# A change to a kernel

A Trainium2 kernel in Tile. Each change is traced through the code before it is run; then its result is given, and at the end why.

## The inputs

From the reference program:

~~~python
D_MODEL = 1024
BATCH = 1
SEQ = 512
DEPTH = 2
CTX_LEN = 256
GRID_W = 64
HEAD_DIM = 64
N_Q_HEADS = 8
N_KV_HEADS = 2
Q_PER_KV = N_Q_HEADS // N_KV_HEADS
ATTN_WIDTH = N_Q_HEADS * HEAD_DIM
KV_WIDTH = N_KV_HEADS * HEAD_DIM
WINDOW = 128
Q_BLOCK = 128
ROPE_BASE = 10000.0
ROPE_PAIRS_PER_AXIS = HEAD_DIM // 4
CONV_WIDTH = 256
CONV_K = 3
SSM_WIDTH = 256
SSM_GROUP = 16
SSM_GROUPS = SSM_WIDTH // SSM_GROUP
SSM_STATE = 64
MIX_WIDTH = ATTN_WIDTH + CONV_WIDTH + SSM_WIDTH
IN_WIDTH = ATTN_WIDTH + 2 * KV_WIDTH + 3 * CONV_WIDTH + SSM_WIDTH
D_FF = 4 * D_MODEL
N_MOD = 6
EPS = 1e-6
NEG_INF = -1e30
kernel_name = 'hybrid_dit_parallel_groups'
_drawn_inputs = setup_inputs
def setup_inputs(seed: int = 0) -> dict:
    key = jax.random.key(seed)
    ks = jax.random.split(key, 24)
    f32 = jnp.float32
    nrm = lambda k, shape, s: jax.random.normal(k, shape, f32) * s
    lam_im_base = jnp.pi * jnp.arange(SSM_STATE, dtype=f32)
    return {
        'x': nrm(ks[0], (BATCH, SEQ, D_MODEL), 1.0),
        'c': nrm(ks[1], (BATCH, D_MODEL), 1.0),
        'ctx': nrm(ks[2], (BATCH, CTX_LEN, D_MODEL), 1.0),
        'c_ctx': nrm(ks[3], (D_MODEL,), 1.0),
        'w_ada': nrm(ks[4], (DEPTH, D_MODEL, N_MOD * D_MODEL), 0.5 * D_MODEL ** -0.5),
        'b_ada': nrm(ks[5], (DEPTH, N_MOD * D_MODEL), 0.02),
        'norm_g': 1.0 + nrm(ks[6], (DEPTH, 4, D_MODEL), 0.02),
        'w_in': nrm(ks[7], (DEPTH, D_MODEL, IN_WIDTH), D_MODEL ** -0.5),
        'conv_w': nrm(ks[8], (DEPTH, CONV_K, CONV_WIDTH), CONV_K ** -0.5),
        'attn_sink': nrm(ks[9], (DEPTH, N_Q_HEADS), 0.5),
        'ssm_lam_re': -0.5 + nrm(ks[10], (DEPTH, 2, SSM_GROUPS, SSM_STATE), 0.01),
        'ssm_lam_im': lam_im_base + nrm(ks[11], (DEPTH, 2, SSM_GROUPS, SSM_STATE), 0.01),
        'ssm_log_dt': jax.random.uniform(ks[12], (DEPTH, 2, SSM_GROUPS), f32,
                                         minval=math.log(1e-3), maxval=math.log(1e-1)),
        'ssm_b_re': nrm(ks[13], (DEPTH, 2, SSM_GROUPS, SSM_STATE, SSM_GROUP), (2 * SSM_GROUP) ** -0.5),
        'ssm_b_im': nrm(ks[14], (DEPTH, 2, SSM_GROUPS, SSM_STATE, SSM_GROUP), (2 * SSM_GROUP) ** -0.5),
        'ssm_c_re': nrm(ks[15], (DEPTH, 2, SSM_GROUPS, SSM_GROUP, SSM_STATE), (2 * SSM_STATE) ** -0.5),
        'ssm_c_im': nrm(ks[16], (DEPTH, 2, SSM_GROUPS, SSM_GROUP, SSM_STATE), (2 * SSM_STATE) ** -0.5),
        'ssm_d': nrm(ks[17], (DEPTH, SSM_WIDTH), 1.0),
        'w_glu': nrm(ks[18], (DEPTH, SSM_WIDTH, SSM_WIDTH), SSM_WIDTH ** -0.5),
        'b_glu': nrm(ks[19], (DEPTH, SSM_WIDTH), 0.02),
        'w_out': nrm(ks[20], (DEPTH, MIX_WIDTH, D_MODEL), MIX_WIDTH ** -0.5),
        'w_mlp_in': nrm(ks[21], (DEPTH, D_MODEL, D_FF), D_MODEL ** -0.5),
        'w_mlp_out': nrm(ks[22], (DEPTH, D_FF, D_MODEL), D_FF ** -0.5),
    }
def setup_inputs(seed=0):
    import zlib
    import numpy as np
    out = dict(_drawn_inputs(seed))
    spreads = {}
    factors = {'norm_g': 2.816,
     'attn_sink': 64.0,
     'ssm_lam_re': 64.0,
     'ssm_lam_im': 34.744,
     'ssm_log_dt': 39.72,
     'ssm_b_re': 50.28,
     'ssm_b_im': 48.576,
     'ssm_c_re': 50.552,
     'ssm_c_im': 49.072,
     'b_glu': 64.0}
    for name, (base, spread) in spreads.items():
        noise = np.random.default_rng([zlib.crc32(name.encode()), seed]).standard_normal(out[name].shape)
        drawn = base * np.exp(spread * noise) if base else spread * noise
        out[name] = __import__('jax').numpy.asarray(drawn.astype(out[name].dtype))
    for name, factor in factors.items():
        out[name] = (out[name] * factor).astype(out[name].dtype)
    return out
~~~

## The kernel

This version passes the check below. Parts that the changes do not touch are left out, as marked.

~~~python
import numpy as np
from contextlib import ExitStack
import concourse.bass as bass
import concourse.tile as tile
from concourse import mybir
F32 = mybir.dt.float32
F32R = mybir.dt.float32r
BF16 = mybir.dt.bfloat16
I32 = mybir.dt.int32
AF = mybir.ActivationFunctionType
OP = mybir.AluOpType
AX = mybir.AxisListType
P = 128
D = 1024
NL = 512
NCX = 256
NT = NL + NCX
NEG = -1e30
MAGIC = 12582912.0
TS = 8
NCH = NT // TS
CCH = NCX // TS
LCH = NL // TS
def consts():
    ident = np.eye(P, dtype=np.float32)
# ... lines 26 to 31 left out
    ar, ac = row[:, None] * fr, col[:, None] * fr
# ... lines 33 to 36 left out
    mask = np.zeros((P, 9, P), np.float32)
# ... lines 38 to 43 left out
def ssm_params(E, a):
    nc, tc = E.nc, E.tc
    V = nc.vector
    cst = E.cst
    E.pw = cst.tile([P, 2, 32, 9], F32, name="ssm_pw")
    E.fz = cst.tile([P, 2, 32], F32, name="ssm_fz")
    E.w8 = cst.tile([P, 2, 32], F32, name="ssm_w8")
    E.r8 = cst.tile([P, 32], F32, name="ssm_r8")
    with tc.tile_pool(name="prm", bufs=1) as pool:
        cnt = [0]
        def new(dt=F32, shape=(P, 32)):
            cnt[0] += 1
            return pool.tile(list(shape), dt, name=f"prm{cnt[0]}")
# ... lines 57 to 60 left out
        def ts(x, s1, op0, s2=None, op1=None, o=None):
            o = new() if o is None else o
            if s2 is None:
                V.tensor_scalar(out=o, in0=x, scalar1=s1, scalar2=None, op0=op0)
            else:
                V.tensor_scalar(out=o, in0=x, scalar1=s1, scalar2=s2, op0=op0, op1=op1)
            return o
        def stt(x, s, y, op0, op1, o=None):
            o = new() if o is None else o
            V.scalar_tensor_tensor(out=o, in0=x, scalar=s, in1=y, op0=op0, op1=op1)
            return o
        def mul(x, y, o=None):
            return tt(x, y, OP.mult, o)
        def add(x, y, o=None):
# ... lines 75 to 102 left out
        def sincos(t):
# ... lines 104 to 134 left out
            ss = ts(bit(ni, 2), -1.0, OP.mult, 1.0, OP.add)
# ... lines 136 to 153 left out
        pt = E.pt('s')
# ... lines 155 to 166 left out
        nre = ts(pw[:, 0, :, 1], 1.0, OP.subtract)
        mx = tt(ts(lr, -1.0, OP.mult), lr, OP.max)
        mi = tt(ts(li, -1.0, OP.mult), li, OP.max)
        mx = tt(mx, mi, OP.max)
        rn = new()
        V.reciprocal(rn, mx)
        ar, ai = mul(lr, rn), mul(li, rn)
        den = add(mul(ar, ar), mul(ai, ai))
        V.reciprocal(den, den)
        den = mul(den, rn)
        nai = ts(ai, -1.0, OP.mult)
        cr, ci = new(), new()
        cmul(nre, pw[:, 1, :, 1], ar, nai, cr, ci, (P, 32))
        mul(cr, den, E.fz[:, 0])
        mul(ci, den, E.fz[:, 1])
        done = 1
# ... lines 183 to 193 left out
        for k in range(3):
            o_r, o_i = (E.w8[:, 0], E.w8[:, 1]) if k == 2 else (new(), new())
            cmul(ur, ui, ur, ui, o_r, o_i, (P, 32))
            ur, ui = o_r, o_i
def ssm_load(E, a, l):
    nc = E.nc
    S = Env()
# ... lines 201 to 203 left out
    for q, nm in enumerate(("ssm_b_re", "ssm_b_im")):
        for d in range(2):
            nc.scalar.dma_start(S.b[:, q, d * 8:(d + 1) * 8],
                                a[nm][l, d].rearrange("(a b) p j -> (b p) a j", b=2))
    for q, nm in enumerate(("ssm_c_re", "ssm_c_im")):
        for d in range(2):
            for k in range(8):
                nc.scalar.dma_start(craw[k * 16:(k + 1) * 16, q, d].rearrange("i (b p) -> i b p", b=2),
                                    a[nm][l, d, 2 * k:2 * k + 2].rearrange("b i p -> i b p"))
    S.c = E.mp.tile([P, 2, 2, P], F32, name="ssm_c", tag="ssm_c", bufs=1)
    pt = E.pt('s')
    for q in range(2):
        for d in range(2):
            nc.tensor.transpose(pt[:, (q * 2 + d) * P:(q * 2 + d + 1) * P], craw[:, q, d], E.ident)
# ... lines 218 to 220 left out
    lc = slice(l * 16, l * 16 + 16)
# ... lines 222 to 224 left out
    V = nc.vector
# ... lines 226 to 236 left out
    V.tensor_mul(S.dd, S.dd, bc(E.ident[:16, :16], 1, 16))
    return S
def ssm_mats(E, S, l, half):
    nc = E.nc
    V, G = nc.vector, nc.gpsimd
    U = {}
    cb = E.mp.tile([P, 2, 2, 4, 2, 16], F32, name="ssm_cb", tag="ssm_cb", bufs=1)
    G.memset(cb, 0.0)
    for g in range(2):
        sl = slice(g * 64, g * 64 + 64)
        for q in range(2):
            G.tensor_copy(cb[sl, q, :, :, g], S.c[sl, q, :, half * 64:half * 64 + 64].rearrange(
                "p d (a i) -> p d a i", i=16))
    for d in range(2):
# ... lines 251 to 253 left out
        cs = slice(c0, c0 + 4)
        bs = slice(b0, b0 + 4)
        u.cs = cs
        x = E.mp.tile([P, 2, 4, 8, 16], F32, name="ssm_x", tag="A4", bufs=2)
        sl = slice(0, 8) if d == 0 else slice(7, None, -1)
        pr, pi = bc(E.pw[:, 0, cs, sl], 3, 16), bc(E.pw[:, 1, cs, sl], 3, 16)
        br, bi = bc(S.bb[:, 0, bs], 2, 8), bc(S.bb[:, 1, bs], 2, 8)
        def cm(o_r, o_i, xr, xi, yr, yi, neg):
            t = E.mp.tile([P, 4, 8, 16], F32, name="ssm_m", tag="T3", bufs=2)
            V.tensor_mul(o_r, xr, yr)
# ... lines 264 to 270 stand in the diff
        u.x = x
        xt = E.mp.tile([P, 2, 4, P], F32, name="ssm_xt", tag="B4", bufs=3)
        for q in range(2):
            pt = E.pt('s')
            for k in range(4):
                nc.tensor.transpose(pt[:, k * P:(k + 1) * P], x[:, q, k].rearrange("p m j -> p (m j)"), E.ident)
            E.copy(xt[:, q].rearrange("p k c -> p (k c)"), pt)
        u.xt = xt
        tab = E.mp.tile([P, 2, 4, NCH], F32, name="ssm_tab", tag="ssm_tab", bufs=2)
        one, zero = (0, 0)
        tb = tab if d == 0 else tab[:, :, :, ::-1]
        G.memset(tb[:, 0, :, 0:1], 1.0)
        G.memset(tb[:, 1, :, 0:1], 0.0)
        wr, wi = E.w8[:, 0, cs], E.w8[:, 1, cs]
        m = 1
        while m < NCH:
            n = min(m, NCH - m)
            wrb, wib = bc(wr, 2, n), bc(wi, 2, n)
            t1 = E.mp.tile([P, 4, 64], F32, name="ssm_tt", tag="tt", bufs=2)[:, :, :n]
            t2 = E.mp.tile([P, 4, 64], F32, name="ssm_tt", tag="tt", bufs=2)[:, :, :n]
            ar, ai = tb[:, 0, :, 0:n], tb[:, 1, :, 0:n]
            o_r, o_i = tb[:, 0, :, m:m + n], tb[:, 1, :, m:m + n]
# ... lines 293 to 299 stand in the diff
            if m < NCH:
                nw = E.mp.tile([P, 4, 4], F32, name="ssm_w", tag="ssm_w", bufs=2)
                V.tensor_mul(nw[:, 2], wr, wr)
                V.tensor_mul(nw[:, 3], wi, wi)
                V.tensor_sub(nw[:, 0], nw[:, 2], nw[:, 3])
# ... lines 305 to 307 left out
    for d in range(2):
        pk = E.pt('s')
        for k in range(4):
            ok = pk[:, k * 32:(k + 1) * 32]
# ... lines 312 to 318 left out
            if d == 0:
# ... lines 320 to 322 left out
                nc.tensor.matmul(pk[:16, k * 32:(k + 1) * 32], yy[:, 0, k, 7], rr, start=False, stop=False,
                                 skip_group_check=True)
                nc.tensor.matmul(pk[:16, k * 32:(k + 1) * 32], yy[:, 1, k, 7], ri, start=False, stop=True,
                                 skip_group_check=True)
        ks = E.mp.tile([P, 8, 16], F32, name="ssm_k", tag="ssm_k", bufs=2)
        E.copy(ks.rearrange("p g i -> p (g i)"), pk[:, :P])
        if d == 0:
            V.tensor_add(ks[:16], ks[:16], S.dd[:, half * 8:half * 8 + 8])
        st = E.strips[l]
        gs = slice(half * 8, half * 8 + 8)
        for m in range(8 if d == 0 else 7):
            dx = 7 + m if d == 0 else m
            E.bdma(st[:, gs, dx, :], ks[m * 16:(m + 1) * 16])
    tm = E.mp.tile([P, 8, P], F32, name="ssm_tm", tag="ssm_tm", bufs=1)
    for m in range(8):
        E.bdma(tm[m * 16:(m + 1) * 16], E.strips[l][:, half * 8:half * 8 + 8, m:m + 8, :].rearrange(
            "j g t i -> j g (t i)"))
    return U, tm
def ssm_out_mat(E, S, u, half, d):
    nc = E.nc
    V, G = nc.vector, nc.gpsimd
    cs = u.cs
    sl = slice(1, 9) if d == 0 else slice(8, 0, -1)
    pr, pi = bc(E.pw[:, 0, cs, sl], 3, 16), bc(E.pw[:, 1, cs, sl], 3, 16)
    pn = slice(half * 64, half * 64 + 64)
    cr = bc(S.c[:, 0, d, pn].rearrange("p (a i) -> p a i", i=16), 2, 8)
    ci = bc(S.c[:, 1, d, pn].rearrange("p (a i) -> p a i", i=16), 2, 8)
    o = E.mp.tile([P, 2, 4, 8, 16], F32, name="ssm_o", tag="B4", bufs=3)
    t1 = E.mp.tile([P, 4, 8, 16], F32, name="ssm_m", tag="T3", bufs=2)
    t2 = E.mp.tile([P, 4, 8, 16], F32, name="ssm_m", tag="T3", bufs=2)
# ... lines 353 to 359 stand in the diff
def ssm_run(E, S, U, tm, u_t, l, half, y_d, lat_only):
    nc = E.nc
    V, G = nc.vector, nc.gpsimd
    sp = {}
    for d in range(2):
        u = U[d]
        c0 = 0 if d == 0 else CCH
        pd = [E.pt('s') for _ in range(2)]
        for q in range(2):
            for k in range(4):
                for g in range(2):
                    nc.tensor.matmul(pd[q][g * 64:g * 64 + 64, k * NCH:(k + 1) * NCH],
                                     u.xt[:, q, k, g * 64:g * 64 + 64],
                                     u_t[:, half * 8 + 2 * k + g, c0:c0 + NCH], start=True, stop=True)
        dr, di = (pd[q][:, :4 * NCH].rearrange("p (k c) -> p k c", k=4) for q in range(2))
        z = E.mp.tile([P, 2, 4, NCH], F32, name="ssm_z", tag="ssm_z", bufs=2)
        t = E.mp.tile([P, 2, 4, NCH], F32, name="ssm_zt", tag="T3", bufs=2)
# ... lines 377 to 381 left out
        G.tensor_add(z[:, 0], z[:, 0], t[:, 0])
        G.tensor_sub(z[:, 1], z[:, 1], t[:, 1])
        zo = E.mp.tile([P, 2, 4, NCH], F32, name="ssm_zo", tag="ssm_z", bufs=2)
        for q in range(2):
            for k in range(4):
                r8 = E.r8[:, u.cs.start + k:u.cs.start + k + 1].to_broadcast([P, NCH])
# ... lines 388 to 390 left out
                V.tensor_tensor_scan(o, r8, i, 0.0, OP.mult, OP.add)
        s = E.mp.tile([P, 2, 4, NCH + CCH], F32, name="ssm_s", tag="A4", bufs=2)
        t = E.mp.tile([P, 2, 4, NCH], F32, name="ssm_zt", tag="T3", bufs=2)
        n = NCH - 1
        if d == 0:
            zs, off = slice(0, n), 1
            G.memset(s[:, :, :, 0:1], 0.0)
        else:
            zs, off = slice(1, NCH), CCH
            G.memset(s[:, :, :, CCH + n:CCH + n + 1], 0.0)
        V.tensor_mul(s[:, 0, :, off:off + n], zo[:, 0, :, zs], tc_[:, :, zs])
        G.tensor_mul(t[:, 0, :, :n], zo[:, 1, :, zs], ts_[:, :, zs])
# ... lines 403 to 409 stand in the diff
        ssm_out_mat(E, S, u, half, d)
    lo = CCH if lat_only else 0
    n = NCH - lo
    for b in range(2):
        py = E.pt('s')
        for gg in range(4):
            k, g = gg, b
            g8 = 2 * k + g
            rows = slice(g * 64, g * 64 + 64)
            o = py[:, gg * n:(gg + 1) * n]
            nc.tensor.matmul(o, tm[:, g8], u_t[:, half * 8 + g8, lo:NCH], start=True, stop=False,
                             skip_group_check=True)
            for d in range(2):
                for q in range(2):
                    nc.tensor.matmul(o, U[d].o[rows, q, k].rearrange("p t i -> p (t i)"),
                                     sp[d][rows, q, k, lo:NCH], start=False, stop=d == 1 and q == 1,
                                     skip_group_check=True)
        py = py[:, :4 * n].rearrange("p (g c) -> p g c", g=4)
        y2 = E.mp.tile([P, 4, NCH], F32, name="ssm_y2", tag="ssm_y", bufs=2)[:, :, :n]
        gl = E.mp.tile([P, 4, NCH], F32, name="ssm_gl", tag="ssm_y", bufs=2)[:, :, :n]
        nc.scalar.activation(y2, py, AF.Square)
        V.tensor_scalar(out=y2, in0=y2, scalar1=0.044715, scalar2=1.0, op0=OP.mult, op1=OP.add)
        V.tensor_mul(y2, y2, py)
        nc.scalar.activation(y2, y2, AF.Tanh, scale=0.7978845608028654)
        V.scalar_tensor_tensor(out=gl, in0=y2, scalar=1.0, in1=py, op0=OP.add, op1=OP.mult)
        g0 = half * 8 + b
        for t in range(8):
            E.bdma(y_d[g0:g0 + 7:2, :, t, lo:NCH].rearrange("g i c -> i g c"), gl[t * 16:(t + 1) * 16])
def ssm_glu(E, pool, a, l, y_d, lat_only, put):
    nc = E.nc
    V = nc.vector
    lo = CCH if lat_only else 0
    n = NCH - lo
    wg = E.t2([P, 2, 256])
    nc.scalar.dma_start(wg, a["w_glu"][l].rearrange("(k p) c -> p k c", p=P))
# ... lines 445 to 466 stand in the diff
    E.bdma = lambda o, i: E.nc.sync.dma_start(o, i)
    E.pt = lambda tag: E.pp.tile([P, 1024 if tag == 'q' else 512], F32, name="ps_" + tag, tag=tag, bufs=E.pb[tag])
    E.f4 = lambda shape, dt=F32: E.f4p.tile(shape, dt, name="f4", tag="f4", bufs=E.nf4)
    E.t2 = lambda shape, dt=F32: E.sm.tile(shape, dt, name="t2", tag="t2", bufs=4)
    E.g4 = lambda shape, dt=F32: E.g4p.tile(shape, dt, name="g4", tag="g4", bufs=E.ng4)
# ... lines 472 to 496 stand in the diff
    shp = list(view.shape)
    raw = E.wp.tile(shp, F32, name="w_raw", tag="w_raw", bufs=E.nraw)
    nc.sync.dma_start(raw, view)
    hi = E.wp.tile(shp, F32R, name="w_hi", tag="w_hi", bufs=E.nhi)
    lo = E.wp.tile(shp, F32R, name="w_lo", tag="w_lo", bufs=E.nhi)
    n = shp[1] // 2
    for k in range(2):
        s = (slice(None), slice(k * n, (k + 1) * n))
        nc.scalar.copy(hi[s], raw[s])
        (nc.gpsimd if k in E.wpool else nc.vector).tensor_sub(lo[s], raw[s], hi[s].bitcast(F32))
    return hi, lo
# ... lines 508 to 511 left out
def sq_sum(E, x, acc):
    dump = E.sm.tile([P, D], BF16, name="dump", tag="dump", bufs=1)
    E.nc.scalar.activation(dump[:, :x.shape[1]], x, AF.Square, accum_out=acc)
def new_ss(E):
    return E.sm.tile([P, 2], F32, name="ss", tag="ss", bufs=12)
def rows_rstd(E, x):
    ss = new_ss(E)
    sq_sum(E, x, ss[:, 0:1])
    return rsqrt_mean(E, ss[:, 0:1])
class Cols:
    def __init__(self, E, alloc, n):
        per = 1024 // n
        self.per, self.n = per, n
        self.t = [[alloc([P, per, n], F32R) for _ in range(8 // per)] for _ in range(2)]
    def __call__(self, q, kc, ts=slice(None)):
        return self.t[q][kc // self.per][:, kc % self.per, ts]
def transpose_mod(E, xn, w, A, sh, dst, ts=slice(None)):
    nc = E.nc
    n = len(xn) * P
    for k in range(8):
        pt = E.pt('m')
        for i, x in enumerate(xn):
            nc.tensor.transpose(pt[:, i * P:(i + 1) * P], x[:, k * P:(k + 1) * P], E.ident)
        a_, s_ = A[:, w, k:k + 1], sh[:, w, k:k + 1]
        hi, lo = dst(0, k, ts), dst(1, k, ts)
        nc.scalar.activation(hi, pt[:, :n], AF.Identity, bias=s_, scale=a_)
        full = E.t2([P, 512])[:, :n]
        nc.vector.tensor_scalar(out=full, in0=pt[:, :n], scalar1=a_, scalar2=s_, op0=OP.mult, op1=OP.add)
        (nc.gpsimd if k % 2 else nc.vector).tensor_sub(lo, full, hi.bitcast(F32))
def ada_init(E, a):
    nc = E.nc
    E.cT = E.cst.tile([P, 8, 32], F32, name="cT")
    with E.tc.tile_pool(name="adai", bufs=1) as pool:
# ... lines 545 to 548 left out
        nc.scalar.activation(t, r, AF.Tanh, scale=0.5)
        nc.vector.tensor_scalar(out=t, in0=t, scalar1=0.5, scalar2=0.5, op0=OP.mult, op1=OP.add)
        nc.vector.tensor_mul(r, r, t)
        pt = E.pt('m')
        nc.tensor.transpose(pt[:, :16], r, E.ident[:16, :16])
# ... lines 554 to 556 left out
def ada_layer(E, a, l):
    M = Env()
    nc = E.nc
    M.mod = [E.cst.tile([P, 2, 16], F32, name=f"mod{l}{s}") for s in range(3)]
    M.A = [E.cst.tile([P, 2, 8], F32, name=f"A{l}{s}") for s in range(2)]
    M.gpre = E.cst.tile([P, 2, 8], F32, name=f"gpre{l}")
    for k in range(2):
# ... lines 564 to 574 stand in the diff
        for b in range(4):
            nc.tensor.matmul(pa[32 * b:32 * b + 32], E.cT[:, kc], raw[:, b * 512:(b + 1) * 512], start=kc == 0,
                             stop=kc == 7)
        yield
    rows = E.t2([P, 512])
    V.memset(rows, 0.0)
    for b in range(4):
        bv = a["b_ada"][l, s * 2048 + b * 512:s * 2048 + (b + 1) * 512].rearrange("(o c) -> o c", o=1)
        nc.sync.dma_start(rows[32 * b:32 * b + 2], bv.to_broadcast([2, 512]))
    V.tensor_add(rows, rows, pa)
    pt = E.pt('a')
    for q in range(4):
        nc.tensor.transpose(pt[:, q * P:(q + 1) * P], rows[:, q * P:(q + 1) * P], E.ident)
    pv = pt.rearrange("p (q b w) -> p q b w", q=4, b=4)
    for w in range(2):
        V.tensor_copy(M.mod[s][:, w].rearrange("p (b q) -> p q b", q=4), pv[:, :, :, w])
    if s != 1:
        k = 0 if s == 0 else 1
        o = 8 if s == 0 else 0
        V.scalar_tensor_tensor(out=M.A[k], in0=M.mod[s][:, :, o:o + 8], scalar=1.0, in1=bc(M.gpre[:, k], 1, 2),
                               op0=OP.add, op1=OP.mult)
    if s != 0:
        k = s - 1
        b0 = 0 if s == 1 else 2
        for b in range(2):
            r0 = 32 * (b0 + b)
            gp = E.t2([P, 512])
            gv = a["norm_g"][l, 1 + 2 * k, b * 512:(b + 1) * 512].rearrange("(o c) -> o c", o=1)
            nc.sync.dma_start(gp[r0:r0 + 2], gv.to_broadcast([2, 512]))
            V.tensor_mul(gp[r0:r0 + 2], gp[r0:r0 + 2], rows[r0:r0 + 2])
            nc.sync.dma_start(M.gd[k, :, b * 512:(b + 1) * 512], gp[r0:r0 + 2])
def load_gate(E, M, k, w):
# ... lines 607 to 675 stand in the diff
    C, S = E.rope[:, t, 0], E.rope[:, t, 1]
    sv = src.rearrange("p (h x) -> p h x", h=nh)
    ov = out.rearrange("p (h x) -> p h x", h=nh)
    V.tensor_mul(ov, sv, bc(C, 1, nh))
    tmp = E.p3([P, 512])
    s4 = src.rearrange("p (h a f n) -> p h a f n", h=nh, a=2, f=2)
    t4 = tmp[:, :nh * 64].rearrange("p (h a f n) -> p h a f n", h=nh, a=2, f=2)
    S4 = S.rearrange("p (a f n) -> p a f n", a=2, f=2)
    for f in range(2):
        V.tensor_mul(t4[:, :, :, f], s4[:, :, :, 1 - f], bc(S4[:, :, f], 1, nh))
    nc.gpsimd.tensor_add(out, out, tmp[:, :nh * 64])
def hybrid_kernel(tc, a, out):
    E = Env()
# ... lines 689 to 695 stand in the diff
        E.sm = ctx.enter_context(tc.tile_pool(name="sm", bufs=1))
        E.wp = ctx.enter_context(tc.tile_pool(name="wp", bufs=1))
        E.f4p = ctx.enter_context(tc.tile_pool(name="f4p", bufs=1))
        E.ident = E.cst.tile([P, P], F32, name="ident")
        nc.sync.dma_start(E.ident, a["k_ident"])
        E.strips = [tc.dram_tile([16, 16, 15, 16], F32, name=f"strips{l}") for l in range(2)]
        E.a, E.out = a, out
        E.h_in = [a["x"][0, t * P:(t + 1) * P] for t in range(4)] + [a["ctx"][0, t * P:(t + 1) * P] for t in range(2)]
        hd = tc.dram_tile([3, 6, P, D], F32, name="h_d")
        E.h_d = [[E.h_in[t] for t in range(6)]] + [[hd[k, t] for t in range(6)] for k in range(3)]
        E.Ms = [None, None]
# ... lines 707 to 712 left out
def psum_phase(E, name, **bufs):
    E.pb = bufs
    return E.tc.tile_pool(name="ps" + name, bufs=1, space=bass.MemoryType.PSUM, reuse_waits="tile")
def block(E, l, cols):
    tc, nc, a = E.tc, E.nc, E.a
    with psum_phase(E, f"w{l}", m=4, s=3, a=1) as E.pp, \
            tc.tile_pool(name=f"ssm{l}", bufs=1, reuse_waits="tile") as E.mp:
        if l == 0:
            cols = startup(E)
        st = phase_w(E, l, cols)
    with psum_phase(E, f"a{l}", m=2, t=2, q=2) as E.pp, \
            tc.tile_pool(name=f"att{l}", bufs=1, reuse_waits="tile") as E.ap:
        phase_a(E, l, cols, st)
    with psum_phase(E, f"m{l}", m=3, a=1, q=2) as E.pp, \
            tc.tile_pool(name=f"mlp{l}", bufs=1, reuse_waits="tile") as E.g4p:
        a2 = phase_post(E, l, st)
        return phase_mlp(E, l, a2)
def drain(gen):
    for _ in gen:
        pass
def startup(E):
    nc, a = E.nc, E.a
    V, G = nc.vector, nc.gpsimd
    E.Ms = [ada_layer(E, a, l) for l in range(2)]
    xs = {}
# ... lines 738 to 747 stand in the diff
def make_cols(E, M, k, xs, slot):
    sh = M.mod[0][:, :, 0:8] if k == 0 else M.mod[1][:, :, 8:16]
    c = Cols(E, E.f4, NCX)
    transpose_mod(E, [xs[4], xs[5]], 1, M.A[k], sh, c)
    L = Cols(E, E.f4, NL)
    transpose_mod(E, [xs[t] for t in range(4)], 0, M.A[k], sh, L)
    return L, c
def phase_w(E, l, cols):
    nc, a, tc = E.nc, E.a, E.tc
    V, G = nc.vector, nc.gpsimd
# ... lines 758 to 760 left out
    segs = ((NL, aL), (NCX, aC))
    y_d = tc.dram_tile([16, 16, 8, NCH], F32, name=f"y_d{l}")
    u_d = tc.dram_tile([16, 16, 8, P], F32, name=f"u_d{l}")
    def ada_steps():
        if l == 0:
            for s in (1, 2):
                yield from ada_slice(E, a, E.Ms[0], 0, s)
    ada = ada_steps()
    def step(n):
        for _ in range(n):
            next(ada, None)
    def w_in_block(c0):
        return wload(E, w_in[:, c0:c0 + 256].rearrange("(k p) c -> p k c", p=P))
    def proj_T(m, w, sg):
        n, A = segs[sg]
        pt = E.pt('m')[:, :n]
        ms = slice(m * P, (m + 1) * P)
        for kc in range(8):
            mm3(nc, pt, w[0][:, kc, ms], w[1][:, kc, ms], A(0, kc), A(1, kc), kc == 0, kc == 7)
        return pt
    cw = E.sm.tile([P, 3, 2], F32, name="cw", tag="cw", bufs=1)
# ... lines 782 to 785 left out
        E.S = ssm_load(E, a, 1)
    for m in range(2):
        us = E.mp.tile([P, 8, P], F32, name="us", tag="A4", bufs=2)
        for sg in (1, 0):
            v = proj_T(m, w, sg).rearrange("p (c t) -> p t c", t=8)
            if sg == 0:
                nc.scalar.copy(us[:, :, CCH:NCH], v)
            else:
                nc.scalar.copy(us[:, :, :CCH], v)
                V.tensor_copy(us[:, :, NCH:], v)
        E.bdma(u_d[m * 8:(m + 1) * 8].rearrange("g i t c -> (g i) t c"), us)
    for t in range(8):
        E.bdma(u_t[(7 - t) * 16:(8 - t) * 16], u_d[:, :, t, :].rearrange("g i c -> i g c"))
    zs, mC = {}, {}
    nsg = 2 if both else 1
    def conv(part, w):
        for m in range(2):
            if part == "cc":
                zs[m] = E.f4([P, 516 + NCX])
                G.memset(zs[m], 0.0)
            for sg in range(nsg):
                n = segs[sg][0]
                o = 514 if sg else 0
                pt = proj_T(m, w, sg)
                z = zs[m]
                if part == "cc":
                    nc.scalar.copy(z[:, o + 1:o + n + 1], pt)
                elif part == "cx":
                    V.tensor_mul(z[:, o + 1:o + n + 1], z[:, o + 1:o + n + 1], pt)
                    if sg == 0:
                        zs["y", m] = E.f4([P, NT])
                    y = zs["y", m][:, (NL if sg else 0):][:, :n]
                    V.tensor_scalar(out=y, in0=z[:, o:o + n], scalar1=cw[:, 0, m:m + 1], scalar2=None, op0=OP.mult)
                    for j in (1, 2):
                        V.scalar_tensor_tensor(out=y, in0=z[:, o + j:o + j + n], scalar=cw[:, j, m:m + 1], in1=y,
                                               op0=OP.mult, op1=OP.add)
                else:
                    if sg == 0:
                        mC[m] = [E.f4([P, NT], F32R) for _ in range(2)]
                    cs = slice(NL if sg else 0, (NL if sg else 0) + n)
                    y = zs["y", m][:, cs]
# ... lines 827 to 846 stand in the diff
def phase_a(E, l, cols, st):
    nc, a = E.nc, E.a
    V, G = nc.vector, nc.gpsimd
    both = l == 0
    nt = 6 if both else 4
    aL, aC = cols
    w_in = a["w_in"][l]
    E.mask = E.ap.tile([P, 9, P], F32, name="mask")
    E.rope = E.ap.tile([P, 4, 2, 64], F32, name="ropet")
    nc.sync.dma_start(E.mask, a["k_mask"])
    nc.sync.dma_start(E.rope, a["k_rope"])
    E.nsink = E.sm.tile([P, 8], F32, name="nsink", tag="nsink", bufs=1)
    sv = a["attn_sink"][l].rearrange("(o c) -> o c", o=1)
    nc.sync.dma_start(E.nsink, sv.to_broadcast([P, 8]))
    V.tensor_scalar(out=E.nsink, in0=E.nsink, scalar1=-1.0, scalar2=None, op0=OP.mult)
    wkv = wload(E, w_in[:, 512:768].rearrange("(k p) c -> p k c", p=P))
    kt = [E.ap.tile([P, 2, NT], F32R, name=f"kt{q}") for q in range(2)]
    vt = E.ap.tile([P, 6, P], F32, name="vt")
    def rows_proj(t, ws, n):
        A, j = (aL, t) if t < 4 else (aC, t - 4)
        pt = E.pt('m')[:, :n]
        kc = 0
        for wh, wl in ws:
            for k in range(wh.shape[1]):
                js = slice(j * P, (j + 1) * P)
                mm3(nc, pt, A(0, kc, js), A(1, kc, js), wh[:, k], wl[:, k], kc == 0, kc == 7)
                kc += 1
        return pt
    for grp in ((4, 5), (0, 1, 2, 3)):
        ks = []
        for t in grp:
            pt = rows_proj(t, [wkv], 256)
            nc.scalar.copy(vt[:, t], pt[:, P:])
            k = E.p3([P, 2, 2, 64])
            if t < 4:
                kr = E.p3([P, P])
                rope(E, kr, pt[:, :P], t, 2)
                G.tensor_copy(k, bc(kr.rearrange("p (h x) -> p h x", h=2), 2, 2))
            else:
                V.tensor_copy(k, bc(pt[:, :P].rearrange("p (h x) -> p h x", h=2), 2, 2))
            ks.append(k)
        for kv in range(2):
            pt = E.pt('t')
            n = len(grp) * P
            for i, k in enumerate(ks):
                nc.tensor.transpose(pt[:, i * P:(i + 1) * P], k[:, kv].rearrange("p e x -> p (e x)"), E.ident)
            ts = slice(0, NL) if len(grp) == 4 else slice(NL, NT)
            nc.scalar.copy(kt[0][:, kv, ts], pt[:, :n])
            V.tensor_sub(kt[1][:, kv, ts], pt[:, :n], kt[0][:, kv, ts].bitcast(F32))
    wq = [wload(E, w_in[k * 512:(k + 1) * 512, 0:512].rearrange("(k p) c -> p k c", p=P)) for k in range(2)]
# ... lines 897 to 904 stand in the diff
        else:
            nc.scalar.copy(q_all[t], pt)
    wo = [wload(E, a["w_out"][l, k * 512:(k + 1) * 512, 0:512].rearrange("(k p) c -> p k c", p=P)) for k in range(2)]
    mS = [[E.f4([P, NT], F32R) for _ in range(2)] for m in range(2)]
    st.mS = mS
    def put(m, th, sg, y, lo):
        f = E.p3([P, 4, NCH])[:, :, :sg.shape[2]]
        V.tensor_mul(f, sg, y)
        for c0, c1, cs in (((CCH, NCH, slice(0, NL)), (0, CCH, slice(NL, NT))) if both else ((0, LCH, slice(0, NL)),)):
            hv, lv = (mS[m][q][:, cs].rearrange("p (c t) -> p t c", t=8)[:, th * 4:th * 4 + 4] for q in range(2))
            nc.scalar.copy(hv, f[:, :, c0:c1])
            G.tensor_sub(lv, f[:, :, c0:c1], hv.bitcast(F32))
    ssm_glu(E, E.ap, a, l, st.y_d, not both, put)
    mAc = [E.f4([P, 4, NCX], F32R) for q in range(2)] if both else None
    mAl = [[E.f4([P, 2, NL], F32R) for kv in range(2)] for q in range(2)]
    st.mA = (mAl, mAc)
    def mix_cols(q, kc, t):
        if kc < 4:
            return mAl[q][kc // 2][:, kc % 2, t * P:(t + 1) * P] if t < 4 else mAc[q][:, kc, (t - 4) * P:(t - 3) * P]
        return (st.mC if kc < 6 else mS)[kc % 2][q][:, t * P:(t + 1) * P]
    def out_proj(t, w):
        pt = E.pt('m')
        for kc in range(8):
            wh, wl = w[kc // 4]
            mm3(nc, pt, mix_cols(0, kc, t), mix_cols(1, kc, t), wh[:, kc % 4], wl[:, kc % 4], kc == 0, kc == 7)
        return pt
    st.out_proj = out_proj
    st.m0, st.ss0 = {}, {}
    m0t = []
    def pass0(i):
        t = order[i]
        pt = out_proj(t, wo)
        if i % 2 == 0:
            m0t.append(E.f4([P, 2, 512]))
        st.m0[t] = m0t[-1][:, i % 2]
# ... lines 940 to 953 stand in the diff
    both = l == 0
    M = E.Ms[l]
    wo = [wload(E, a["w_out"][l, k * 512:(k + 1) * 512, 512:1024].rearrange("(k p) c -> p k c", p=P))
          for k in range(2)]
    gates = {}
    xs = {}
    sh = M.mod[1][:, :, 8:16]
    aC = aL = None
    if not both:
        aL = Cols(E, E.g4, NL)
    for i, t in enumerate(st.order):
        w = 0 if t < 4 else 1
        if w not in gates:
            gates[w] = load_gate(E, M, 0, w)
        h = E.g4([P, D])
        nc.sync.dma_start(h, E.h_d[2 * l][t])
        pt = st.out_proj(t, wo)
        sq_sum(E, pt, st.ss0[t][:, 1:2])
        ss = new_ss(E)
        V.tensor_add(ss[:, 0:1], st.ss0[t][:, 0:1], st.ss0[t][:, 1:2])
        r = rsqrt_mean(E, ss[:, 0:1])
        tt = E.g4([P, D])
        V.scalar_tensor_tensor(out=tt[:, 512:], in0=pt, scalar=r, in1=gates[w][:, 512:], op0=OP.mult, op1=OP.mult)
        V.scalar_tensor_tensor(out=tt[:, :512], in0=st.m0[t], scalar=r, in1=gates[w][:, :512], op0=OP.mult,
                               op1=OP.mult)
        G.tensor_add(h[:, :512], h[:, :512], tt[:, :512])
        V.tensor_add(h[:, 512:], h[:, 512:], tt[:, 512:])
        nc.sync.dma_start(E.h_d[2 * l + 1][t], h)
        r = rows_rstd(E, h)
        V.tensor_scalar(out=tt, in0=h, scalar1=r, scalar2=None, op0=OP.mult)
        xs[t] = tt
        if t == 5:
            aC = Cols(E, E.g4, NCX)
            transpose_mod(E, [xs[4], xs[5]], 1, M.A[1], sh, aC)
        if not both and t % 2 == 1:
            transpose_mod(E, [xs[t - 1], xs[t]], 0, M.A[1], sh, aL, slice((t - 1) * P, (t + 1) * P))
    if both:
        aL = Cols(E, E.f4, NL)
        transpose_mod(E, [xs[t] for t in range(4)], 0, M.A[1], sh, aL)
    return aL, aC
def phase_mlp(E, l, cols):
    nc, a = E.nc, E.a
    V, G = nc.vector, nc.gpsimd
    both = l == 0
    M = E.Ms[l]
# ... lines 999 to 1001 left out
    order = list(range(nt))
    facc = {}
    gates = {}
    xs = {}
    def ada_steps():
        if l == 0:
            for s in range(3):
                yield from ada_slice(E, a, E.Ms[1], 1, s)
    ada = ada_steps()
    def mlp1(h1, c, w, sg, part=None):
        n, A = (NL, aL) if sg == 0 else (NCX, aC)
        ts = part if part else slice(0, n)
        n = ts.stop - ts.start
        ms = slice((c % 2) * P, (c % 2 + 1) * P)
        pt = E.pt('m')[:, :n]
        for kc in range(8):
            mm3(nc, pt, w[0][:, kc, ms], w[1][:, kc, ms], A(0, kc, ts), A(1, kc, ts), kc == 0, kc == 7)
# ... lines 1019 to 1021 left out
        V.scalar_tensor_tensor(out=s, in0=pt, scalar=0.0, in1=r, op0=OP.max, op1=OP.mult)
        hi, lo = (h1[sg][q](c)[:, ts] for q in range(2))
        nc.scalar.copy(hi, s)
        V.tensor_sub(lo, s, hi.bitcast(F32))
    def h1_tiles():
        h1 = {}
        tl = [[E.f4([P, 2, NL], F32R) for _ in range(2)] for _ in range(2)]
        h1[0] = [lambda c, q=q: tl[q][c // 2][:, c % 2] for q in range(2)]
        if both:
            tcx = [E.f4([P, 4, NCX], F32R) for _ in range(2)]
            h1[1] = [lambda c, q=q: tcx[q][:, c] for q in range(2)]
        return h1
    for g in range(8):
# ... lines 1035 to 1042 left out
        def get2(k):
            r0 = g * 512 + k * 256
            ws.append(wload(E, w2[r0:r0 + 256].rearrange("(k p) c -> p k c", p=P)))
# ... lines 1046 to 1048 left out
        if g == 0:
            sgs = ((1, None), (0, None)) if both else ((0, slice(0, 256)), (0, slice(256, 512)))
            for sg, part in sgs:
                for c in range(4):
                    mlp1(h1, c, w[c // 2], sg, part)
# ... lines 1054 to 1062 left out
        for t in order:
# ... lines 1064 to 1067 left out
            pq = E.pt('q')
            if g == 7:
# ... lines 1070 to 1074 left out
                ss = new_ss(E)
# ... lines 1076 to 1104 left out
    drain(ada)
# ... lines 1106 to 1123 left out
~~~

## The check

Each version is built for the chip and then run in the instruction-level simulator with its race detector on. The run must end, and the outputs must be finite and agree with the reference within bounds. A version can fail by a data race, a semaphore race, a deadlock, NaN or inf, wrong values, a read of memory that it has not written, or a refusal by the build. The simulator fills memory that was never written with NaN and refuses most reads of bytes that still belong to an earlier tile. Tile gives a tile its slot at its first write; tiles of one tag take their slots in the order in which the code first writes them, while other ready work may be reordered; a deadlock over slots is found when the kernel is built. The race detector takes semaphore waits and drains, with what follows from them, as order. Queue order serves between TensorE's matmuls and transposes, except in the row-tile case below; on another engine it does not order a compute instruction's write after an earlier compute instruction's read, whatever the distance. It also counts as data races, when nothing orders them, two engines on one PSUM bank and 32-partition quadrant, reads included; two matmuls from different row tiles of one tiling mode into one bank and quadrant; and two Pool instructions in which different Q7 cores both read or both write the same 16 partitions, the cores being counted from each operand's start partition. A wait on an engine's compute instruction covers its earlier compute instructions. Most reads of SBUF or PSUM bytes last written under another tensor's name are refused, padding included.

## Change 1, to the kernel above

~~~diff
--- before.py
+++ after.py
@@ -264,7 +264,7 @@
             G.tensor_mul(t, xi, yi)
             V.tensor_sub(o_r, o_r, t)
             t = E.mp.tile([P, 4, 8, 16], F32, name="ssm_m", tag="T3", bufs=2)
-            V.tensor_mul(o_i, xr, yi)
+            G.tensor_mul(o_i, xr, yi)
             G.tensor_mul(t, xi, yr)
             V.tensor_add(o_i, o_i, t) if not neg else V.tensor_sub(o_i, t, o_i)
         cm(x[:, 0], x[:, 1], pr, pi, br, bi, False)
@@ -293,7 +293,7 @@
             V.tensor_mul(o_r, ar, wrb)
             G.tensor_mul(t1, ai, wib)
             V.tensor_sub(o_r, o_r, t1)
-            V.tensor_mul(o_i, ar, wib)
+            G.tensor_mul(o_i, ar, wib)
             G.tensor_mul(t2, ai, wrb)
             V.tensor_add(o_i, o_i, t2)
             m *= 2
@@ -353,7 +353,7 @@
     V.tensor_mul(o[:, 0], pr, cr)
     G.tensor_mul(t1, pi, ci)
     V.tensor_add(o[:, 0], o[:, 0], t1)
-    V.tensor_mul(o[:, 1], pr, ci)
+    G.tensor_mul(o[:, 1], pr, ci)
     G.tensor_mul(t2, pi, cr)
     V.tensor_sub(o[:, 1], o[:, 1], t2)
     u.o = o
@@ -403,7 +403,7 @@
         V.tensor_mul(s[:, 1, :, off:off + n], zo[:, 0, :, zs], ts_[:, :, zs])
         G.tensor_mul(t[:, 1, :, :n], zo[:, 1, :, zs], tc_[:, :, zs])
         V.tensor_sub(s[:, 0, :, off:off + n], s[:, 0, :, off:off + n], t[:, 0, :, :n])
-        V.tensor_add(s[:, 1, :, off:off + n], s[:, 1, :, off:off + n], t[:, 1, :, :n])
+        G.tensor_add(s[:, 1, :, off:off + n], s[:, 1, :, off:off + n], t[:, 1, :, :n])
         if d == 1 and not lat_only:
             G.tensor_copy(s[:, :, :, 0:CCH], s[:, :, :, NCH:NCH + CCH])
         sp[d] = s
@@ -445,22 +445,22 @@
     bg = pool.tile([P, 2], F32, name="glu_b", tag="glu_b", bufs=1)
     nc.scalar.dma_start(bg, a["b_glu"][l].rearrange("(k p) -> p k", p=P))
     V.tensor_scalar(out=bg, in0=bg, scalar1=0.5, scalar2=None, op0=OP.mult)
-    yc = []
-    for k in range(2):
-        y = pool.tile([P, 8, NCH], F32, name="glu_y", tag="p3", bufs=E.np3)
-        E.bdma(y[:, :, :n], y_d[k * 8:(k + 1) * 8, :, :, lo:NCH].rearrange("g i t c -> (g i) t c"))
-        yc.append(y)
-    for m in range(2):
-        for th in range(2):
+    for th in range(2):
+        tsl = slice(th * 4, th * 4 + 4)
+        yc = []
+        for k in range(2):
+            y = pool.tile([P, 4, NCH], F32, name="glu_y", tag="p3", bufs=E.np3)[:, :, :n]
+            E.bdma(y, y_d[k * 8:(k + 1) * 8, :, tsl, lo:NCH].rearrange("g i t c -> (g i) t c"))
+            yc.append(y)
+        for m in range(2):
             pz = E.pt('t')
             o = pz[:, :4 * n].rearrange("p (t c) -> p t c", t=4)
             for k in range(2):
-                nc.tensor.matmul(o, wg[:, k, m * P:(m + 1) * P], yc[k][:, th * 4:th * 4 + 4, :n], start=k == 0,
-                                 stop=k == 1)
+                nc.tensor.matmul(o, wg[:, k, m * P:(m + 1) * P], yc[k], start=k == 0, stop=k == 1)
             sg = pool.tile([P, 4, NCH], F32, name="glu_s", tag="p3", bufs=E.np3)[:, :, :n]
             nc.scalar.activation(sg, o, AF.Tanh, bias=bg[:, m:m + 1], scale=0.25)
             V.tensor_scalar(out=sg, in0=sg, scalar1=0.25, scalar2=0.25, op0=OP.mult, op1=OP.add)
-            put(m, th, sg, yc[m][:, th * 4:th * 4 + 4, :n], lo)
+            put(m, th, sg, yc[m], lo)
 def setup(E, tc, a):
     E.tc, E.nc = tc, tc.nc
     E.copy = lambda o, i: E.nc.scalar.copy(o, i)
@@ -472,25 +472,29 @@
     E.p3 = lambda shape, dt=F32: E.ap.tile(shape, dt, name="p3", tag="p3", bufs=E.np3)
 def rsqrt_mean(E, ss):
     V = E.nc.vector
-    def new(dt=F32):
-        return E.sm.tile([P, 1], dt, name="rs", tag="rs", bufs=24)
+    n = ss.shape[1]
     def ts(x, s1, op0, s2=None, op1=None, dt=F32):
-        o = new(dt)
+        o = E.sm.tile([P, 8], dt, name="rs", tag="rs", bufs=24)[:, :n]
         if s2 is None:
             V.tensor_scalar(out=o, in0=x, scalar1=s1, scalar2=None, op0=op0)
         else:
             V.tensor_scalar(out=o, in0=x, scalar1=s1, scalar2=s2, op0=op0, op1=op1)
         return o
+    def stt(x, s, y, op0, op1):
+        o = E.sm.tile([P, 8], F32, name="rs", tag="rs", bufs=24)[:, :n]
+        V.scalar_tensor_tensor(out=o, in0=x, scalar=s, in1=y, op0=op0, op1=op1)
+        return o
     v = ts(ss, 1.0 / D, OP.mult, 1e-6, OP.add)
     i = ts(v.bitcast(I32), 1, OP.logical_shift_right, dt=I32)
     z = ts(i, -1.0, OP.mult, float(0x5F3759DF), OP.add, dt=I32).bitcast(F32)
     for k in range(3):
-        t = ts(z, v, OP.mult, z, OP.mult)
+        if n == 1:
+            t = ts(z, v, OP.mult, z, OP.mult)
+        else:
+            t = stt(stt(z, 1.0, z, OP.mult, OP.mult), 1.0, v, OP.mult, OP.mult)
         if k < 2:
             v = ts(v, 0.25, OP.mult)
-        zn = new()
-        V.scalar_tensor_tensor(out=zn, in0=t, scalar=3.0, in1=z, op0=OP.subtract, op1=OP.mult)
-        z = zn
+        z = stt(t, 3.0, z, OP.subtract, OP.mult)
     return ts(z, -0.125, OP.mult)
 def wload(E, view):
     nc = E.nc
@@ -564,11 +568,12 @@
         nc.scalar.dma_start(M.gpre[:, k], a["norm_g"][l, 2 * k].rearrange("(k p) -> p k", p=P))
     M.gd = E.tc.dram_tile([2, 2, D], F32, name=f"gd{l}")
     return M
-def ada_slice(E, a, M, l, s):
+def ada_slice(E, a, M, l, s, tags=("w_raw",)):
     nc = E.nc
     V = nc.vector
     for kc in range(8):
-        raw = E.wp.tile([P, 2048], F32, name="w_raw", tag="w_raw", bufs=E.nraw)
+        tg = tags[kc % len(tags)]
+        raw = E.wp.tile([P, 2048], F32, name="w_raw", tag=tg, bufs=E.nraw if tg == "w_raw" else E.nhi)
         nc.sync.dma_start(raw, a["w_ada"][l, kc * P:(kc + 1) * P, s * 2048:(s + 1) * 2048])
         if kc == 0:
             pa = E.pt('a')
@@ -607,69 +612,72 @@
     g = E.f4([P, D])
     E.nc.sync.dma_start(g, M.gd[k, w:w + 1].to_broadcast([P, D]))
     return g
-def attention(E, blk, q, lat, kt_h, kt_l, v, mix):
+def attn_scores(E, blk, kv, q, lat, kt):
     nc = E.nc
     V = nc.vector
     keys = ([k for k in (blk - 1, blk, blk + 1) if 0 <= k < 4] if lat else []) + [4, 5]
     nk = len(keys)
     nl = nk - 2
     moff = {0: 1, 1: 0, 2: 0, 3: 5}[blk] if lat else 3
-    for kv in range(2):
+    pt = E.pt('t')
+    for i in range(2):
+        h = kv * 4 + 2 * i
+        nc.tensor.transpose(pt[:, i * P:(i + 1) * P], q[:, h * 64:(h + 2) * 64], E.ident)
+    qs = E.ap.tile([P, 2, 2, P], F32R, name="qs", tag="qs", bufs=2)
+    pv = pt[:, :256].rearrange("p (i t) -> p i t", i=2)
+    for e in range(2):
+        a_, b_ = slice(64 * e, 64 * e + 64), slice(64 - 64 * e, 128 - 64 * e)
+        nc.scalar.copy(qs[a_, :, e], pv[a_])
+        V.tensor_sub(qs[b_, :, e], pv[a_], qs[a_, :, e].bitcast(F32))
+    p = [E.p3([P, 5 * P]) for _ in range(4)]
+    st = E.sm.tile([P, 4, 4], F32, name="st", tag="st", bufs=4)
+    mx, nm, sm, es = (st[:, k] for k in range(4))
+    for i in range(4):
+        pq = E.pt('q')
+        l0 = 512 - nl * P
+        qi = qs[:, i // 2, i % 2]
+        if nl:
+            rk = slice(keys[0] * P, (keys[0] + nl) * P)
+            nc.tensor.matmul(pq[:, l0:512], qi, kt[0][:, kv, rk], start=True, stop=False)
+            nc.tensor.matmul(pq[:, l0:512], qi, kt[1][:, kv, rk], start=False, stop=True)
+        nc.tensor.matmul(pq[:, 512:768], qi, kt[0][:, kv, NL:], start=True, stop=False)
+        nc.tensor.matmul(pq[:, 512:768], qi, kt[1][:, kv, NL:], start=False, stop=True)
+        V.tensor_tensor_reduce(out=p[i][:, :nk * P], in0=pq[:, l0:768],
+                               in1=E.mask[:, moff:moff + nk].rearrange("p a b -> p (a b)"), scale=0.125,
+                               scalar=-3e38, op0=OP.add, op1=OP.max, accum_out=mx[:, i:i + 1])
+    h4 = slice(kv * 4, kv * 4 + 4)
+    V.scalar_tensor_tensor(out=nm, in0=mx, scalar=-1.0, in1=E.nsink[:, h4], op0=OP.mult, op1=OP.min)
+    V.tensor_sub(es, nm, E.nsink[:, h4])
+    nc.scalar.activation(es, es, AF.Exp)
+    for i in range(4):
+        nc.scalar.activation(p[i][:, :nk * P], p[i][:, :nk * P], AF.Exp, bias=nm[:, i:i + 1],
+                             accum_out=sm[:, i:i + 1])
+    V.tensor_add(sm, sm, es)
+    V.reciprocal(sm, sm)
+    for i in range(4):
+        V.tensor_scalar(out=p[i][:, :nk * P], in0=p[i][:, :nk * P], scalar1=sm[:, i:i + 1], scalar2=None,
+                        op0=OP.mult)
+    return p, keys
+def attn_values(E, kv, p, keys, v, mix):
+    nc = E.nc
+    V = nc.vector
+    nk = len(keys)
+    pts = E.ap.tile([P, 5, 512], F32, name="pts", tag="pts", bufs=1)
+    for j in range(nk):
         pt = E.pt('t')
-        for i in range(2):
-            h = kv * 4 + 2 * i
-            nc.tensor.transpose(pt[:, i * P:(i + 1) * P], q[:, h * 64:(h + 2) * 64], E.ident)
-        qs = E.ap.tile([P, 2, 2, P], F32R, name="qs", tag="qs", bufs=2)
-        pv = pt[:, :256].rearrange("p (i t) -> p i t", i=2)
+        for i in range(4):
+            nc.tensor.transpose(pt[:, i * P:(i + 1) * P], p[i][:, j * P:(j + 1) * P], E.ident)
+        (V.tensor_copy if j % 2 else E.copy)(pts[:, j], pt)
+    po = E.pt('t')
+    for j in range(nk):
+        vv = v[:, keys[j], kv * 64:(kv + 1) * 64]
+        pr = pts[:, j].rearrange("p (a e t) -> p a e t", a=2, e=2)
         for e in range(2):
-            a_, b_ = slice(64 * e, 64 * e + 64), slice(64 - 64 * e, 128 - 64 * e)
-            nc.scalar.copy(qs[a_, :, e], pv[a_])
-            V.tensor_sub(qs[b_, :, e], pv[a_], qs[a_, :, e].bitcast(F32))
-        p = [E.p3([P, 5 * P]) for _ in range(4)]
-        st = E.sm.tile([P, 4, 4], F32, name="st", tag="st", bufs=4)
-        mx, nm, sm, es = (st[:, k] for k in range(4))
-        for i in range(4):
-            pq = E.pt('q')
-            l0 = 512 - nl * P
-            qi = qs[:, i // 2, i % 2]
-            if nl:
-                rk = slice(keys[0] * P, (keys[0] + nl) * P)
-                nc.tensor.matmul(pq[:, l0:512], qi, kt_h[:, kv, rk], start=True, stop=False)
-                nc.tensor.matmul(pq[:, l0:512], qi, kt_l[:, kv, rk], start=False, stop=True)
-            nc.tensor.matmul(pq[:, 512:768], qi, kt_h[:, kv, NL:], start=True, stop=False)
-            nc.tensor.matmul(pq[:, 512:768], qi, kt_l[:, kv, NL:], start=False, stop=True)
-            V.tensor_tensor_reduce(out=p[i][:, :nk * P], in0=pq[:, l0:768],
-                                   in1=E.mask[:, moff:moff + nk].rearrange("p a b -> p (a b)"), scale=0.125,
-                                   scalar=-3e38, op0=OP.add, op1=OP.max, accum_out=mx[:, i:i + 1])
-        h4 = slice(kv * 4, kv * 4 + 4)
-        V.scalar_tensor_tensor(out=nm, in0=mx, scalar=-1.0, in1=E.nsink[:, h4], op0=OP.mult, op1=OP.min)
-        V.tensor_sub(es, nm, E.nsink[:, h4])
-        nc.scalar.activation(es, es, AF.Exp)
-        for i in range(4):
-            nc.scalar.activation(p[i][:, :nk * P], p[i][:, :nk * P], AF.Exp, bias=nm[:, i:i + 1],
-                                 accum_out=sm[:, i:i + 1])
-        V.tensor_add(sm, sm, es)
-        V.reciprocal(sm, sm)
-        for i in range(4):
-            eng = V if i < 2 else nc.gpsimd
-            eng.tensor_scalar(out=p[i][:, :nk * P], in0=p[i][:, :nk * P], scalar1=sm[:, i:i + 1], scalar2=None,
-                              op0=OP.mult)
-        pts = E.ap.tile([P, 5, 512], F32, name="pts", tag="pts", bufs=1)
-        for j in range(nk):
-            pt = E.pt('t')
-            for i in range(4):
-                nc.tensor.transpose(pt[:, i * P:(i + 1) * P], p[i][:, j * P:(j + 1) * P], E.ident)
-            (E.copy if j % 2 else V.tensor_copy)(pts[:, j], pt)
-        po = E.pt('t')
-        for j in range(nk):
-            vv = v[:, keys[j], kv * 64:(kv + 1) * 64]
-            pr = pts[:, j].rearrange("p (a e t) -> p a e t", a=2, e=2)
-            for e in range(2):
-                nc.tensor.matmul(po[e * 64:(e + 1) * 64, :256], vv, pr[:, :, e], start=j == 0, stop=j == nk - 1)
-        pv = po[:, :256].rearrange("p (a t) -> p a t", a=2)
-        mh, ml = mix(0, kv), mix(1, kv)
-        nc.scalar.copy(mh, pv)
-        V.tensor_sub(ml, pv, mh.bitcast(F32))
+            nc.tensor.matmul(po[e * 64:(e + 1) * 64, :256], vv, pr[:, :, e], start=j == 0, stop=j == nk - 1)
+    pv = po[:, :256].rearrange("p (a t) -> p a t", a=2)
+    mh, ml = mix(0), mix(1)
+    nc.scalar.copy(mh, pv)
+    V.tensor_sub(ml, pv, mh.bitcast(F32))
 def rope(E, out, src, t, nh):
     nc = E.nc
     V = nc.vector
@@ -689,7 +697,7 @@
     setup(E, tc, a)
     nc = E.nc
     V, G = nc.vector, nc.gpsimd
-    E.nraw, E.nhi, E.nf4, E.ng4, E.np3 = 2, 2, 19, 12, 6
+    E.nraw, E.nhi, E.nf4, E.ng4, E.np3 = 2, 2, 19, 12, 9
     E.wpool = (1,)
     with ExitStack() as ctx:
         E.cst = ctx.enter_context(tc.tile_pool(name="cst", bufs=1))
@@ -738,10 +746,13 @@
     for t in (4, 5, 0, 1, 2, 3):
         xs[t] = E.f4([P, D])
         nc.sync.dma_start(xs[t], E.h_in[t])
-    drain(ada_slice(E, a, E.Ms[0], 0, 0))
+    drain(ada_slice(E, a, E.Ms[0], 0, 0, ("w_raw", "w_hi", "w_lo")))
+    ss = E.sm.tile([P, 8], F32, name="ss6", tag="ss6", bufs=1)
     for t in (4, 5, 0, 1, 2, 3):
-        r = rows_rstd(E, xs[t])
-        V.tensor_scalar(out=xs[t], in0=xs[t], scalar1=r, scalar2=None, op0=OP.mult)
+        sq_sum(E, xs[t], ss[:, t:t + 1])
+    r = rsqrt_mean(E, ss[:, :6])
+    for t in (4, 5, 0, 1, 2, 3):
+        V.tensor_scalar(out=xs[t], in0=xs[t], scalar1=r[:, t:t + 1], scalar2=None, op0=OP.mult)
     E.S = ssm_load(E, a, 0)
     E.U0 = ssm_mats(E, E.S, 0, 0)
     return make_cols(E, E.Ms[0], 0, xs, 0)
@@ -827,20 +838,21 @@
                     V.tensor_mul(y, y, pt)
                     nc.scalar.copy(mC[m][0][:, cs], y)
                     G.tensor_sub(mC[m][1][:, cs], y, mC[m][0][:, cs].bitcast(F32))
+    step(2)
     wcc = w_in_block(1024)
-    step(3)
+    step(2)
     wcx = w_in_block(1280)
-    step(3)
+    step(2)
     U0 = ssm_mats(E, E.S, l, 0) if l else E.U0
     ssm_run(E, E.S, *U0, u_t, l, 0, y_d, not both)
     conv("cc", wcc)
     U1 = ssm_mats(E, E.S, l, 1)
     wcb = w_in_block(768)
-    step(4)
+    step(5)
     conv("cx", wcx)
     ssm_run(E, E.S, *U1, u_t, l, 1, y_d, not both)
+    step(6)
     conv("cb", wcb)
-    step(7)
     st = Env()
     st.mC, st.y_d = mC, y_d
     return st
@@ -897,8 +909,8 @@
     order = list(range(4, nt)) + list(range(4))
     st.order = order
     q_all = {}
-    for t in order:
-        q_all[t] = E.ap.tile([P, 512], F32, name="q", tag="q", bufs=6)
+    def q_proj(t):
+        q_all[t] = E.ap.tile([P, 512], F32, name="q", tag="q", bufs=4)
         pt = rows_proj(t, wq, 512)
         if t < 4:
             rope(E, q_all[t], pt, t, 8)
@@ -940,14 +952,25 @@
         st.ss0[t] = new_ss(E)
         nc.scalar.copy(st.m0[t], pt)
         sq_sum(E, st.m0[t], st.ss0[t][:, 0:1])
-    for i, t in enumerate(order):
-        ts = slice((t % 4) * P, (t % 4 + 1) * P)
-        def mix(q, kv):
-            return mAl[q][kv][:, :, ts] if t < 4 else mAc[q][:, kv * 2:kv * 2 + 2, ts]
-        attention(E, t % 4, q_all[t], t < 4, kt[0], kt[1], vt, mix)
-        if i > 0:
-            pass0(i - 1)
-    pass0(len(order) - 1)
+    for t in order[:3]:
+        q_proj(t)
+    units = [(i, t, kv) for i, t in enumerate(order) for kv in range(2)]
+    prev = None
+    for u in units + [None]:
+        if u:
+            i, t, kv = u
+            if kv == 0 and i + 3 < len(order):
+                q_proj(order[i + 3])
+            pk = attn_scores(E, t % 4, kv, q_all[t], t < 4, kt)
+        if prev:
+            (i0, t0, kv0), pk0 = prev
+            ts = slice((t0 % 4) * P, (t0 % 4 + 1) * P)
+            def mix(q):
+                return mAl[q][kv0][:, :, ts] if t0 < 4 else mAc[q][:, kv0 * 2:kv0 * 2 + 2, ts]
+            attn_values(E, kv0, *pk0, vt, mix)
+            if kv0 == 1:
+                pass0(i0)
+        prev = (u, pk) if u else None
 def phase_post(E, l, st):
     nc, a = E.nc, E.a
     V, G = nc.vector, nc.gpsimd
~~~

### Trace

1. The diff, hunk by hunk.
   - `cm`, the `tab` loop, `ssm_out_mat` and `ssm_run`: four V products or sums become G (tags A4, B4, ssm_tab).
   - `ssm_glu`: the `th` loop moves outside, and `glu_y` becomes [P,4,NCH] in tag p3.
   - `rsqrt_mean`: [P,8] tiles sliced to `n` columns, with an `stt` path for n > 1.
   - `ada_slice`: raw tiles rotate over tags w_raw, w_hi, w_lo in startup.
   - Attention is split into `attn_scores` and `attn_values`; the softmax scaling is all on V, and the `pts` copies swap engines.
   - `np3` goes from 6 to 9.
   - `startup`: one `rsqrt_mean` over `ss6` with six columns.
   - `phase_w`: the `step` counts and their places change.
   - `phase_a`: `q_proj(t)` becomes a function called from the attention loop, tag q goes from 6 to 4 slots, and scores run one unit ahead of values.

2. Are the new Pool operands legal? `o_i`, `ar`, `wib`, `pr`, `ci`, `s` and `t` are all SBUF tiles. The PSUM page of the Trainium skill bars GpSimd from PSUM, and none of these is there. Each operand starts at partition 0 with 128 partitions, so each core keeps its own 16. In `cm`, G writes `o_i` and `t`, then V combines them; Tile adds the cross-engine waits. `o_i` in the table occupies m..m+n and `ar` 0..n, which are disjoint. This closes.

3. `ssm_glu`. Per `th`, two `glu_y` tiles, then for each m one `sg` and one `f` from `put`: at most 2+1+1 live with some overlap, against 9 slots. The matmul streams `yc[k]`, [P,4,n], matching `o`; 4*96 = 384 columns fit one bank. `put` now gets a tile already cut to the four t values. The values stay as before.

4. `rsqrt_mean` with n=6. `stt(z,1.0,z)` gives z*z, and the second `stt` multiplies by v, which equals the one-column z*v*z. `ss6` columns 0..5 are each written by `sq_sum` before `ss[:, :6]` is read; columns 6 and 7 are never read. `r[:, t:t+1]` is a [P,1] scalar. Closed.

5. `ada_slice` tags. A raw tile is 2048 F32 = 8192 B, and w_hi of [P,8,256] is 8192 B too; `bufs` is `nhi` for both, so the tag is consistent. kc = 0 uses w_raw, 1 w_hi, 2 w_lo, and 7 w_hi. Each is read by its four matmuls and released, so no holder remains. The `step` totals are 2+2+2+5+6 = 17, as 3+3+4+7 = 17 was; two slices yield 8 times each, and the 17th `next` ends the generator. Closed.

6. Space in the att pool. p3's largest tile was 8*96*4 = 3072 B, six of them 18432; it is now 640*4 = 2560 B, nine of them 23040. Tag q falls from 6*2048 to 4*2048, minus 4096. The net is +512 B, plus 32 B for `ss6`; the rs tiles of 32 B fit the old padding. Growth is small; the total cannot be formed.

7. Slots of p3 and q in the loop. At `kv == 0` in a middle trip, the previous unit holds 4 `p`, rope's `tmp` takes 1, and the new unit takes 4: 9 of 9. Tag q: before scores of i, tiles i..i+3 live, 4 of 4; q of i-1 had its last read in scores (i-1, 1), earlier in the code. Neither stalls for ever.

8. Where does moving `q_proj` put the reads of `wq`? `wq = [wload(...) for k in range(2)]` writes two w_hi and two w_lo tiles. With `E.nraw, E.nhi = 2, 2`, both slots of each tag are then held by `wq`. Before the change, all q projections stood ahead of `wo = [wload(E, a["w_out"]...) for k in range(2)]`, so `wq` was fully read before `wo` was written. Now the `def q_proj(t)` body stands there and its calls come after: `for t in order[:3]: q_proj(t)`, then `q_proj(order[i + 3])` inside the loop. So `wo`'s `nc.scalar.copy(hi[s], raw[s])` must wait for `wq`'s release, which waits for the last `q_proj`.

9. Can the last `q_proj` run before `wo` is needed? For l = 0, `order` is 4,5,0,1,2,3, six tiles. By hand:
   - Before the loop: q_proj of indices 0, 1, 2.
   - u=(0,0): q_proj index 3, scores.
   - u=(0,1): scores, values (0,0).
   - u=(1,0): q_proj index 4, scores, values (0,1); `kv0 == 1`, so `pass0(0)`.
   - u=(1,1): scores, values (1,0).
   - u=(2,0): q_proj index 5, the last reader of `wq`, then scores and `pass0(1)`.

   So `pass0(0)` stands before q_proj index 5 in the code.

10. Is there an edge that forces that order? `out_proj` takes `pt = E.pt('m')` and writes it with `mm3` from `wh`, `wl` of `wo`. `rows_proj` takes `E.pt('m')` as well. Tag m tiles are first written in code order, so q_proj index 5 cannot first write its m tile until `pass0(0)` has written its own. That first write needs `wo`'s w_hi tile filled. That needs a `wq` slot released. That needs q_proj index 5. The chain closes on itself: q_proj 5 → `pass0(0)` → `wo` → `wq` release → q_proj 5.

11. Could other slots open it? `rows_proj(t, wq, 512)` loops over both entries of `ws`, so neither `wq` tile is released early. The `w_raw` slots do not matter, since the copies' targets are missing. More m slots would not help, because the order of first writes in the tag is what binds. Reordering of ready work does not help either, as `wo`'s copies are never ready. No printed line resets `nhi` in `phase_a`; the unprinted lines between phases are not guessed at.

12. Layer 1: `order` has 4 tiles, the last projection is index 3 at u=(0,0), ahead of `pass0(0)` at u=(1,0). No cycle there; layer 0 comes first and has it regardless.

13. Weighing: the arithmetic, operands and p3 and q counts close. The cycle over w_hi/w_lo and the m tag in layer 0 is fixed by code order and holds on every schedule. Forecast: the build finds a slot deadlock.

Verdict before the run: it deadlocks (chance of passing: 4 in 100).

### Result

The version deadlocked.

~~~text
DeadlockException: Deadlock detected!
Tile nsink_10301 (needed by I-10302, InstDMACopy from kernel.py::872) is waiting for a slot of tag 'nsink' (without tag= or offset=, a tile's tag is its name) of pool 'sm' (bufs=1); all of that tag's slots are held by nsink_2327.
Tile w_hi_2575 (needed by I-2577, InstTensorCopy from kernel.py::509) is waiting for a slot of tag 'w_hi' (without tag= or offset=, a tile's tag is its name) of pool 'wp' (bufs=2); all of that tag's slots are held by w_hi_2559, w_hi_2567.
Tile w_raw_3991 (needed by I-3992, InstDMACopy from kernel.py::503) is waiting for a slot of tag 'w_raw' (without tag= or offset=, a tile's tag is its name) of pool 'wp' (bufs=2); all of that tag's slots are held by w_raw_2573, w_raw_2581.
Tile ps_q_3121 (needed by I-3122, InstMatmult from kernel.py::641) is waiting for a slot of tag 'q' of pool 'psa0' (bufs=2); all of that tag's slots are held by ps_q_3109, ps_q_3115.
If the tiles on a line above must be live at the same time, raise bufs= for their tag or give some of them another tag.
  line 1143, in kernel: with tile.TileContext(nc) as tc:
~~~

## Trying a fix

Step 10 found this fault. In the message, w_hi_2575 is the copy target of `wo` (kernel.py::509), and w_hi_2559 and w_hi_2567 are `wq`'s, held for `q_proj(order[5])`, which stands behind `pass0(0)`. The repair must put that projection first; delaying `pass0` by one block costs no slot.

~~~diff
--- before.py
+++ after.py
@@ -969,7 +969,8 @@
                 return mAl[q][kv0][:, :, ts] if t0 < 4 else mAc[q][:, kv0 * 2:kv0 * 2 + 2, ts]
             attn_values(E, kv0, *pk0, vt, mix)
-            if kv0 == 1:
-                pass0(i0)
+            if kv0 == 1 and i0 > 0:
+                pass0(i0 - 1)
         prev = (u, pk) if u else None
+    pass0(len(order) - 1)
 def phase_post(E, l, st):
     nc, a = E.nc, E.a
~~~

`pass0(0)` now follows values (1,1) in trip (2,0), behind the last projection, whose q slot is freed by scores (1,1). Tag f4 reaches 8+4+4+2+1 = 19 of 19 there, and `mAl` then takes the slots that `aL` frees. Every block still gets one `pass0`. Space is unchanged, but its total cannot be formed, and later faults may have been hidden; the repair more likely passes than not. Chance of passing: 80 in 100.

The patched version passed the check.

The patched version passed the check, so the build found no slot deadlock and no second fault showed; it was not run on a chip. The patch cures the fault for the check and keeps the split attention and four q slots. It puts every `pass0` but the last one block later in the code; the last one already stood behind all attention units. That order was not the only way to break the cycle, as the try's "must" has it: `nhi` = 4, which lets `wq` and `wo` be live together, would break it too, if the space allows. The run confirms that the space fits, but gives no total.

## Why change 1 failed

The deciding rule comes from the check's text: tiles of one tag are first written in code order. The projection and `out_proj` share PSUM tag m, so the last reader of the old weights could not pass the first user of the new ones. Before the change, all q projections stood ahead of `wo`, which kept them clear. The stalled PSUM tag q is likely a consequence: that projection's `tmp` precedes the next unit's `p` tiles in p3.

On a chip. The build stops while the instructions are being ordered, so no program exists and nothing reaches a chip.

The trace in hindsight. Steps 8 to 10, which decided the case, hold: the message confirms the deadlock in tag w_hi, and the patched version passed once the order between the last projection and `pass0(0)` was turned round. Step 7 closed only the slot counts of p3 and the SBUF tag q. Its "Neither stalls for ever" is false beyond those counts, since in the failing version the last projection never writes its q tile. It also did not follow the PSUM tag q, where a consequence appeared. Step 12's clearing of layer 1 was not tested by the failing version; the patched version built and ran both layers, with the later `pass0`.

To carry over. When a change moves the readers of weight tiles into a loop that also consumes the next weights of the same full tag, list the first writes of every tag the two users share, and check that in each of these tags the last reader of the old weights makes its first write before the first user of the new ones.
